# LayerNorm variance of the conformer branch computed in token blocks on 32-partition groups, then spread back with an extra PSUM unit

A Trainium2 kernel in raw Bass, reviewed for correctness before it was run.

## The reference

~~~python
import jax, jax.numpy as jnp
from jax import lax
import numpy as np
D_MODEL = 1024
BATCH = 1
SEQ = 512
DEPTH = 1
DEC_BATCH = 8
DEC_SEQ = 1
PAST_LEN = 4096
PAGE_SIZE = 128
W_CONF = D_MODEL // 2
CONF_K = 31
POOL_WINDOWS = (2, 4, 8, 16)
N_POOL_GROUPS = 4
W_POOL = D_MODEL // 2
POOL_GW = W_POOL // N_POOL_GROUPS
POOL_OUT_GW = D_MODEL // N_POOL_GROUPS
POOL_BUF = 15
W_SC = D_MODEL // 2
SC_K = 3
N_BRANCH = 3
SPLIT_SIZES = (W_CONF, W_CONF, W_POOL, W_SC, W_SC, W_SC, D_MODEL, D_MODEL, D_MODEL)
D_IN = 2 * W_CONF + W_POOL + 3 * W_SC + N_BRANCH * D_MODEL
N_GROUPS = 4
EXP_PER_GROUP = 4
N_EXPERTS = N_GROUPS * EXP_PER_GROUP
TOP_K_INNER = 2
D_FF_EXPERT = D_MODEL // 2
EPS = 1e-6
kernel_name = "hybrid_conv_pool_shortconv_hmoe_step"
def _rmsnorm(x, g):
    xf = x.astype(jnp.float32)
    y = xf * lax.rsqrt(jnp.mean(xf * xf, axis=-1, keepdims=True) + EPS)
    return (y * g.astype(jnp.float32)).astype(x.dtype)
def _layernorm(x, g, b):
    xf = x.astype(jnp.float32)
    mu = jnp.mean(xf, axis=-1, keepdims=True)
    var = jnp.mean(jnp.square(xf - mu), axis=-1, keepdims=True)
    y = (xf - mu) * lax.rsqrt(var + EPS)
    return (y * g.astype(jnp.float32) + b.astype(jnp.float32)).astype(x.dtype)
def _causal_dwconv(u, buf, w):
    k = w.shape[0]
    full = jnp.concatenate([buf.astype(u.dtype), u], axis=1)
    y = lax.conv_general_dilated(full, w.astype(u.dtype)[:, None, :], window_strides=(1,),
                                 padding='VALID', dimension_numbers=('NWC', 'WIO', 'NWC'),
                                 feature_group_count=u.shape[-1])
    return y, full[:, full.shape[1] - (k - 1):]
def _multiscale_pool(u, buf, pos0, pool_w, pool_scale):
    t = u.shape[1]
    full = jnp.concatenate([buf.astype(u.dtype), u], axis=1)
    fullf = full.astype(jnp.float32)
    cs = jnp.concatenate([jnp.zeros_like(fullf[:, :1]), lax.cumsum(fullf, axis=1)], axis=1)
    pos = pos0 + jnp.arange(t)
    off = POOL_BUF + 1
    outs = []
    for gi, w in enumerate(POOL_WINDOWS):
        sl = slice(gi * POOL_GW, (gi + 1) * POOL_GW)
        win_sum = cs[:, off:off + t, sl] - cs[:, off - w:off - w + t, sl]
        count = jnp.minimum(pos + 1, w).astype(jnp.float32)
        pooled = (win_sum / count[None, :, None]).astype(u.dtype) - u[..., sl]
        outs.append(jnp.einsum('btc,co->bto', pooled, pool_w[gi]))
    y = jnp.concatenate(outs, axis=-1) * pool_scale
    return y, full[:, full.shape[1] - POOL_BUF:]
def _mixer(h, buf_a, buf_b, buf_c, pos0, w_in, conf_dw, conf_dw_b, conf_ln_g, conf_ln_b,
           conf_pw, pool_w, pool_scale, sc_dw, sc_out, w_o):
    z = jnp.einsum('btd,de->bte', h, w_in)
    idx = [int(i) for i in np.cumsum(SPLIT_SIZES)[:-1]]
    a_val, a_gate, u_b, s_x, s_b, s_c, z_ga, z_gb, z_gc = jnp.split(z, idx, axis=-1)
    u_a = a_val * jax.nn.sigmoid(a_gate)
    v_a, nb_a = _causal_dwconv(u_a, buf_a, conf_dw)
    v_a = v_a + conf_dw_b
    y_a = jnp.einsum('btc,cd->btd', jax.nn.silu(_layernorm(v_a, conf_ln_g, conf_ln_b)), conf_pw)
    y_b, nb_b = _multiscale_pool(u_b, buf_b, pos0, pool_w, pool_scale)
    v_c, nb_c = _causal_dwconv(s_c * s_x, buf_c, sc_dw)
    y_c = jnp.einsum('btc,cd->btd', s_b * v_c, sc_out)
    m = jax.nn.sigmoid(z_ga) * y_a + jax.nn.sigmoid(z_gb) * y_b + jax.nn.sigmoid(z_gc) * y_c
    return jnp.einsum('btd,de->bte', m, w_o), nb_a, nb_b, nb_c
def _moe(h, rg, rg_b, re, re_b, w1, w3, w2):
    b, t, d = h.shape
    hf = h.reshape(b * t, d)
    gp = jax.nn.softmax((hf @ rg + rg_b).astype(jnp.float32), axis=-1)
    gidx = jnp.argmax(gp, axis=-1)
    gval = jnp.take_along_axis(gp, gidx[:, None], axis=1)[:, 0]
    el = (hf @ re + re_b).astype(jnp.float32).reshape(-1, N_GROUPS, EXP_PER_GROUP)
    sel = jnp.take_along_axis(el, gidx[:, None, None], axis=1)[:, 0]
    tv, ti = lax.top_k(jax.nn.softmax(sel, axis=-1), TOP_K_INNER)
    tv = tv / jnp.sum(tv, axis=-1, keepdims=True)
    w_inner = jnp.sum(jax.nn.one_hot(ti, EXP_PER_GROUP, dtype=jnp.float32) * tv[..., None], axis=1)
    comb = (jax.nn.one_hot(gidx, N_GROUPS, dtype=jnp.float32)[:, :, None]
            * (gval[:, None, None] * w_inner[:, None, :])).reshape(-1, N_EXPERTS).astype(h.dtype)
    y = jnp.zeros_like(hf)
    for e in range(N_EXPERTS):
        act = jax.nn.silu(hf @ w1[e]) * (hf @ w3[e])
        y = y + (act @ w2[e]) * comb[:, e:e + 1]
    return y.reshape(b, t, d)
def _run_group(x, c, st_a, st_b, st_c, pos0, P):
    new_a, new_b, new_c = [], [], []
    sc = jax.nn.silu(c)
    for l in range(DEPTH):
        mod = sc @ P['w_ada'][l] + P['b_ada'][l]
        sh1, s1, g1, sh2, s2, g2 = jnp.split(mod[:, None, :], 6, axis=-1)
        h = _rmsnorm(x, P['norm1_g'][l]) * (1 + s1) + sh1
        m, na, nb, nc = _mixer(h, st_a[l], st_b[l], st_c[l], pos0, P['w_in'][l], P['conf_dw'][l],
                               P['conf_dw_b'][l], P['conf_ln_g'][l], P['conf_ln_b'][l],
                               P['conf_pw'][l], P['pool_w'][l], P['pool_scale'][l],
                               P['sc_dw'][l], P['sc_out'][l], P['w_o'][l])
        x = x + g1 * m
        h = _rmsnorm(x, P['norm2_g'][l]) * (1 + s2) + sh2
        x = x + g2 * _moe(h, P['router_g'][l], P['router_g_b'][l], P['router_e'][l],
                          P['router_e_b'][l], P['exp_w1'][l], P['exp_w3'][l], P['exp_w2'][l])
        new_a.append(na); new_b.append(nb); new_c.append(nc)
    y = _rmsnorm(x, P['final_g'])
    return y, jnp.stack(new_a, 0), jnp.stack(new_b, 0), jnp.stack(new_c, 0)
def setup_inputs(seed: int = 0) -> dict:
    key = jax.random.key(seed)
    ks = jax.random.split(key, 32)
    f = jnp.float32
    nrm = lambda k, s, sc: jax.random.normal(k, s, f) * sc
    D = D_MODEL
    return {
        'x_prompt': nrm(ks[0], (BATCH, SEQ, D), 1.0),
        'x_sample': nrm(ks[1], (DEC_BATCH, DEC_SEQ, D), 1.0),
        'state_conf': nrm(ks[2], (DEPTH, DEC_BATCH, CONF_K - 1, W_CONF), 1.0),
        'state_pool': nrm(ks[3], (DEPTH, DEC_BATCH, POOL_BUF, W_POOL), 1.0),
        'state_sconv': nrm(ks[4], (DEPTH, DEC_BATCH, SC_K - 1, W_SC), 1.0),
        'c_prompt': nrm(ks[5], (BATCH, D), 1.0),
        'c_sample': nrm(ks[6], (DEC_BATCH, D), 1.0),
        'w_ada': nrm(ks[7], (DEPTH, D, 6 * D), 0.5 * D ** -0.5),
        'b_ada': nrm(ks[8], (DEPTH, 6 * D), 0.01),
        'norm1_g': 1.0 + nrm(ks[9], (DEPTH, D), 0.02),
        'norm2_g': 1.0 + nrm(ks[10], (DEPTH, D), 0.02),
        'final_g': 1.0 + nrm(ks[11], (D,), 0.02),
        'w_in': nrm(ks[12], (DEPTH, D, D_IN), D ** -0.5),
        'conf_dw': nrm(ks[13], (DEPTH, CONF_K, W_CONF), CONF_K ** -0.5),
        'conf_dw_b': nrm(ks[14], (DEPTH, W_CONF), 0.01),
        'conf_ln_g': 1.0 + nrm(ks[15], (DEPTH, W_CONF), 0.02),
        'conf_ln_b': nrm(ks[16], (DEPTH, W_CONF), 0.02),
        'conf_pw': nrm(ks[17], (DEPTH, W_CONF, D), W_CONF ** -0.5),
        'pool_w': nrm(ks[18], (DEPTH, N_POOL_GROUPS, POOL_GW, POOL_OUT_GW), POOL_GW ** -0.5),
        'pool_scale': 1.0 + nrm(ks[19], (DEPTH, D), 0.1),
        'sc_dw': nrm(ks[20], (DEPTH, SC_K, W_SC), SC_K ** -0.5),
        'sc_out': nrm(ks[21], (DEPTH, W_SC, D), W_SC ** -0.5),
        'w_o': nrm(ks[22], (DEPTH, D, D), D ** -0.5),
        'router_g': nrm(ks[23], (DEPTH, D, N_GROUPS), D ** -0.5),
        'router_g_b': nrm(ks[24], (DEPTH, N_GROUPS), 0.01),
        'router_e': nrm(ks[25], (DEPTH, D, N_EXPERTS), D ** -0.5),
        'router_e_b': nrm(ks[26], (DEPTH, N_EXPERTS), 0.01),
        'exp_w1': nrm(ks[27], (DEPTH, N_EXPERTS, D, D_FF_EXPERT), D ** -0.5),
        'exp_w3': nrm(ks[28], (DEPTH, N_EXPERTS, D, D_FF_EXPERT), D ** -0.5),
        'exp_w2': nrm(ks[29], (DEPTH, N_EXPERTS, D_FF_EXPERT, D), D_FF_EXPERT ** -0.5),
    }
def reference(x_prompt, x_sample, state_conf, state_pool, state_sconv, c_prompt, c_sample,
              w_ada, b_ada, norm1_g, norm2_g, final_g, w_in, conf_dw, conf_dw_b, conf_ln_g,
              conf_ln_b, conf_pw, pool_w, pool_scale, sc_dw, sc_out, w_o, router_g, router_g_b,
              router_e, router_e_b, exp_w1, exp_w3, exp_w2):
    P = dict(w_ada=w_ada, b_ada=b_ada, norm1_g=norm1_g, norm2_g=norm2_g, final_g=final_g,
             w_in=w_in, conf_dw=conf_dw, conf_dw_b=conf_dw_b, conf_ln_g=conf_ln_g,
             conf_ln_b=conf_ln_b, conf_pw=conf_pw, pool_w=pool_w, pool_scale=pool_scale,
             sc_dw=sc_dw, sc_out=sc_out, w_o=w_o, router_g=router_g, router_g_b=router_g_b,
             router_e=router_e, router_e_b=router_e_b, exp_w1=exp_w1, exp_w3=exp_w3, exp_w2=exp_w2)
    dt = x_prompt.dtype
    z_a = jnp.zeros((DEPTH, BATCH, CONF_K - 1, W_CONF), dt)
    z_b = jnp.zeros((DEPTH, BATCH, POOL_BUF, W_POOL), dt)
    z_c = jnp.zeros((DEPTH, BATCH, SC_K - 1, W_SC), dt)
    y_prompt, conf_p, pool_p, sconv_p = _run_group(x_prompt, c_prompt, z_a, z_b, z_c, 0, P)
    y_sample, conf_s, pool_s, sconv_s = _run_group(x_sample, c_sample, state_conf, state_pool,
                                                    state_sconv, PAST_LEN, P)
    return (y_prompt, y_sample, conf_p, conf_s, pool_p, pool_s, sconv_p, sconv_s)
_drawn_inputs = setup_inputs
def setup_inputs(seed=0):
    import zlib
    import numpy as np
    out = dict(_drawn_inputs(seed))
    spreads = {}
    factors = {'b_ada': 3.357,
     'final_g': 8.084,
     'conf_dw_b': 8.0,
     'conf_ln_g': 31.755,
     'conf_ln_b': 30.673,
     'pool_scale': 3.274,
     'router_g_b': 54.232,
     'router_e_b': 64.0,
     'norm2_g': 8.0}
    for name, (base, spread) in spreads.items():
        noise = np.random.default_rng([zlib.crc32(name.encode()), seed]).standard_normal(out[name].shape)
        drawn = base * np.exp(spread * noise) if base else spread * noise
        out[name] = __import__('jax').numpy.asarray(drawn.astype(out[name].dtype))
    for name, factor in factors.items():
        out[name] = (out[name] * factor).astype(out[name].dtype)
    return out
~~~

## The kernel before

This version passed the check below.

Parts that the change does not touch are left out, as marked.

~~~python
from contextlib import ExitStack
import numpy as np
import concourse.bass as bass
from concourse import mybir
ALU = mybir.AluOpType
ACT = mybir.ActivationFunctionType
AX = mybir.AxisListType
F32 = mybir.dt.float32
F32R = mybir.dt.float32r
BF16 = mybir.dt.bfloat16
I32 = mybir.dt.int32
P = 128
D = 1024
KD = D // P
NP = 512
ND = 8
NT = NP + ND
HT = NT // 2
NTILE = NP // P + 1
W = D // 2
KW = W // P
CK = 31
SK = 3
WINDOWS = (2, 4, 8, 16)
PB = 15
DIN = 6 * W + 3 * D
NG = 4
EG = 4
NE = NG * EG
FF = D // 2
KF = FF // P
EPS = 1e-6
COLS = 512
G_ADA = 6 * D // COLS
G_IN = DIN // COLS
RAW = 6
SPLIT = 4
QUARTER = 1024
TURN = 12
G_NAT = 2
G_HEAD = 4
G_GAP = 2
ITEMS = [("a", g) for g in range(G_NAT, G_HEAD)] + [("z", 0), ("z", 1)]
for _g in range(G_ADA - G_GAP - G_HEAD):
    ITEMS += [("a", G_HEAD + _g), ("z", 2 + _g)]
ITEMS += [("z", _g) for _g in range(2 + G_ADA - G_GAP - G_HEAD, G_IN)]
A_AT = {g: ITEMS.index(("a", g)) for g in range(G_NAT, G_ADA - G_GAP)}
Z_AT = [ITEMS.index(("z", g)) for g in range(G_IN)]
N_HEAD = 4 * (G_HEAD - G_NAT)
N_MIX = 4 * len(ITEMS)
N_APART = 2
C_LO = 32
N_WO = N_MIX + 9
N_EXP = N_WO + 8
MAX_TILES = NE + 2 * NT // P
LISTED = MAX_TILES + 1
CHOICES = 2 * NTILE
NR = NG + NE
END_EARLY = (0, 4)
END_ORDER = (0, 4, 1, 2, 3)
END_BANK = (6, 2, 0, 4, 6)
MERGE_ORDER = (4, 5, 6, 7, 0, 1, 2, 3)
R_TAPS, R_STAPS, R_CB, R_LG, R_LB, R_N1, R_PS = 0, 31, 34, 35, 36, 37, 39
R_BIAS = 41
N_PARAM = 45
def trunk_step(nc, x_prompt, x_sample, state_conf, state_pool, state_sconv, c_prompt, c_sample, w_ada,
               b_ada, norm1_g, norm2_g, final_g, w_in, conf_dw, conf_dw_b, conf_ln_g, conf_ln_b, conf_pw,
               pool_w, pool_scale, sc_dw, sc_out, w_o, router_g, router_g_b, router_e, router_e_b, exp_w1,
               exp_w3, exp_w2, y_prompt, y_sample, conf_p, conf_s, pool_p, pool_s, sconv_p, sconv_s):
    mod_dram = nc.dram_tensor("mod_rows", [ND + 1, 3 * D], F32, kind="Internal").ap()
    h2_dram = nc.dram_tensor("h2_rows", [NT, D], F32, kind="Internal").ap()
    y_dram = nc.dram_tensor("expert_rows", [MAX_TILES * P, D], F32, kind="Internal").ap()
    ctx = ExitStack()
    with ctx:
        def sb(name, shape, dt=F32):
            return ctx.enter_context(nc.sbuf_tensor(name, shape, dt))
        def sem(name):
            return ctx.enter_context(nc.semaphore(name))
# ... lines 79 to 116 left out
        ps = ctx.enter_context(nc.psum_tensor("ps", [P, 8, 512], F32))
# ... lines 118 to 147 left out
        def split_slot(n):
            return (n - (n > N_MIX)) % SPLIT
        def splits(n):
            return n + 1 - (n > N_MIX)
        x_in = carve(region_a, 0, NTILE, D)
# ... lines 153 to 164 left out
        sc2_dec = carve(region_a, 10240, D)
        n2b = carve(region_a, 11264, D)
        more_raw = [region_a[:, at:at + QUARTER] for at in range(7168, 12288, QUARTER)]
        mod = region_b[0:C_LO + 16, 0:2 * D]
        xnT = carve(region_b, 4280, KD, NP)
        nat_place = [region_b[:, at:at + QUARTER] for at in (2048, 3072, 8376, 9400, 10424, 11448, 12472)]
        nat_place.append(region_a[:, 9728:9728 + QUARTER])
        UA, UB, UC = CK - 1 + NT, PB + NT, SK - 1 + NT
        ua = carve(region_b, 0, KW, UA)
        va = carve(region_b, 2200, KW, NT)
        ub = carve(region_b, 4280, KW, UB)
        pooled = carve(region_b, 6420, KW, NT)
        uc = carve(region_b, 8500, KW, UC)
        sbr = carve(region_b, 10588, KW, NT)
        squares = carve(region_b, 0, KW, NT)
        rstdT = carve(region_b, 4280, NT)
        tail = carve(region_b, 8500, 3, W)[0:40]
        h2 = [carve(region_b, at, D) for at in (0, 1024, 6144)]
        h2T = carve(region_b, 2048, KD, P)
        t_row = carve(region_b, 3072, D)
        sq_row = carve(region_b, 4096, D)
        xg = carve(region_b, 5120, D)
        silu_t = carve(region_b, 7168, FF)
        act_t = carve(region_b, 7680, FF)
        y_t = carve(region_b, 8192, D)
        g1_dec = carve(region_b, 9216, D)
        sh2_dec = carve(region_b, 10240, D)
        g2_dec = carve(region_b, 11264, D)
        late_raw = [raw[:, (N_EXP - N_APART + c) % RAW, :] for c in range(6)]
        yg = [[carve(region_b, at + D * n, D) for n in range(2)] for at in (9216, 0, 5120)] + [late_raw[0:2], late_raw[2:4]]
        diag = late_raw[4][:, 0:6 * P].rearrange("p (a t) -> p a t", t=P)
# ... lines 196 to 253 left out
        scaleT_ready = sem("scaleT_ready")
        ssq_ready = sem("ssq_ready")
        root_ready = sem("root_ready")
        ms_ready = sem("ms_ready")
        xn_ready = sem("xn_ready")
        xT_done = sem("xT_done")
        xT_out = sem("xT_out")
        hT_sum = sem("hT_sum")
        z_done = sem("z_done")
        set_free = [sem(f"set_free{m}") for m in range(4)]
        z_dve = sem("z_dve")
        pads_ready = sem("pads_ready")
        conv_ready = sem("conv_ready")
        sq_ready = sem("sq_ready")
        sq_summed = sem("sq_summed")
        centred = sem("centred")
        branch_b = sem("branch_b")
        branch_c = sem("branch_c")
        normed = sem("normed")
        branch_a = sem("branch_a")
        sbr_hi_done = sem("sbr_hi_done")
        sbr_lo_done = sem("sbr_lo_done")
        va_hi_done = sem("va_hi_done")
        va_lo_done = sem("va_lo_done")
        mix_done = sem("mix_done")
        tail_ready = sem("tail_ready")
        merged = sem("merged")
        wo_done = sem("wo_done")
        t_ready = sem("t_ready")
        left_done = sem("left_done")
        sampled_ready = sem("sampled_ready")
# ... lines 285 to 359 left out
        in_row = carve(region_b, 3072 + P, NTILE * P).bitcast(BF16).rearrange("p (c s) -> p c s", s=P)
        onehot = routing(2, NTILE, NE)
        last_base = carve(region_b, route_at[0] - 2 * NTILE * NE, 1)
        last_row, is_last, share_part, slot_e = (carve(region_b, route_at[0] - 2 * NTILE * (NE - 1 - n), 2, NTILE) for n in range(4))
        assert route_at[0] <= 13500
        exp_in = (gdiff, col1[:, :, 4])
        exp_out = (exp_g, col1[:, :, 5])
        def rows(i):
            return P if i < NP // P else ND
        def halves(m):
            return ps[:, 2 * m:2 * m + 2, 0:HT]
        def split(ap):
            return ap.rearrange("p (h t) -> p h t", h=2)
        def z_complete(g, m):
            return (z_done, 3 * g + m + 1) if m < 3 else (quarter_used, 4 * Z_AT[g] + 4)
        def unit_done(n):
            if n < 12:
                return mix_done, n + 1
            t = n - 12
            return (mix_done, 12 + t // 2 + 1) if t % 2 == 0 else (quarter_used, splits(N_MIX + 1 + t // 2))
        row_loads = [
            (params[R_TAPS:R_TAPS + CK, :], conf_dw[0]),
            (params[R_STAPS:R_STAPS + SK, :], sc_dw[0]),
            (params[R_CB:R_CB + 1, :], conf_dw_b),
            (params[R_LG:R_LG + 1, :], conf_ln_g),
            (params[R_LB:R_LB + 1, :], conf_ln_b),
            (params[R_N1:R_N1 + 2, :], norm1_g.rearrange("a (h c) -> (a h) c", h=2)),
            (params[R_PS:R_PS + 2, :], pool_scale.rearrange("a (h c) -> (a h) c", h=2)),
            (params[R_BIAS:R_BIAS + 4, :], b_ada[0, 0:2 * D].rearrange("(h c) -> h c", h=4)),
        ]
        state_loads = [
            (sconv_raw[0:16, :], state_sconv[0].rearrange("s r c -> (s r) c")),
            (conf_raw[0:120, 0, :], state_conf[0, 0:4].rearrange("s r c -> (s r) c")),
            (conf_raw[0:120, 1, :], state_conf[0, 4:8].rearrange("s r c -> (s r) c")),
            (pool_raw[0:120, :], state_pool[0].rearrange("s r c -> (s r) c")),
# ... lines 395 to 397 left out
        def _(sp):
# ... lines 399 to 438 left out
            def free(n):
                if n - RAW == N_MIX:
                    sp.wait_ge(mix_done, 11)
                else:
                    sp.wait_ge(hi_done, splits(n - RAW))
                    sp.wait_ge(lo_done, splits(n - RAW))
            free(N_MIX)
            load(N_MIX, 4, pool_w[0].rearrange("g p n -> p g n"))
# ... lines 447 to 458 left out
            def turn_free(c, j):
                if j is not None:
                    sp.wait_ge(hi_done, TURN * j + (splits(N_EXP + c) - TURN))
                    sp.wait_ge(lo_done, TURN * j + (splits(N_EXP + c) - TURN))
                elif c < RAW:
# ... lines 464 to 526 left out
        def _(pe):
# ... lines 528 to 627 left out
            def z_quarter(g, q):
# ... lines 629 to 631 left out
                for m in range(4):
                    ms = slice(m * P, (m + 1) * P)
                    if q == 0:
                        pe.wait_ge(set_free[m], g + 1)
                        if m == 2 and g == 0:
                            turn_mod(3, 6, 0).then_inc(modT_done, 1)
# ... lines 638 to 649 left out
                    if q == 3 and m < 3:
                        mm.then_inc(z_done, 1)
                mm.then_inc(quarter_used, 1)
            for i in range(G_HEAD - G_NAT, len(ITEMS)):
                kind, g = ITEMS[i]
                if kind == "a":
                    pe.wait_ge(set_free[2], 1 + sum(at < i for at in Z_AT))
                    if g - G_HEAD < 3:
                        turn_states(g - G_HEAD)
# ... lines 659 to 663 left out
            unit = [0]
            def next_set():
                s = unit[0] % 4
                pe.wait_ge(set_free[s], 1 + G_IN + unit[0] // 4)
                unit[0] += 1
                return s
            def product(s, lhs, rhs, n):
                for k in range(n):
                    for h in range(2):
                        mm = pe.matmul(ps[:, 2 * s + h, 0:HT], lhs(k), rhs(k)[:, h * HT:(h + 1) * HT], start=(k == 0), stop=(k == n - 1))
                return mm.then_inc(mix_done, 1)
            def raw_weights(n, k):
                place, ready, count = raw_place(n)
# ... lines 677 to 680 left out
            s = next_set()
            for c in range(KW):
                pe.transpose(ps[0:38, 2 * s, c * P:(c + 1) * P], ua[:, c, UA - 38:UA], ident[:, :])
                t = pe.transpose(ps[0:23, 2 * s + 1, c * P:(c + 1) * P], ub[:, c, UB - 23:UB], ident[:, :])
            t.then_inc(mix_done, 1)
            s = next_set()
            pe.wait_ge(branch_c, KW)
            for c in range(KW):
                t = pe.transpose(ps[0:10, 2 * s, c * P:(c + 1) * P], uc[:, c, UC - 10:UC], ident[:, :])
            t.then_inc(mix_done, 1)
            pe.wait_ge(branch_b, len(WINDOWS))
            w = raw_weights(N_MIX, 4)
            for j in range(KD):
                g = j // 2
                product(next_set(), lambda k: w[:, g, (j % 2) * P:(j % 2 + 1) * P], lambda k: pooled[:, g, :], 1)
            pe.wait_ge(sq_summed, 1)
            product(next_set(), lambda k: ones_w[:, :], lambda k: squares[:, 0, :], 1)
            for t in range(2 * KD):
                n = N_MIX + 1 + t // 2
                if t == 0:
                    pe.wait_ge(sbr_lo_done, KW)
                if t % 2 == 0:
                    pe.wait_ge(lo_done, splits(n))
                s = next_set()
                w_h, w_l = split_weights(n, KW)
                for k in range(KW):
                    kk = k + (KW if t < KD else 0)
                    if t == KD:
                        pe.wait_ge(va_lo_done, k + 1)
                    for w, x, start, stop in ((w_h, hT_hi, k == 0, False), (w_h, hT_lo, False, False), (w_l, hT_hi, False, k == KW - 1)):
                        for h in range(2):
                            mm = pe.matmul(ps[:, 2 * s + h, 0:HT], w[:, k, (t % 2) * P:(t % 2 + 1) * P], x[:, kk, h * HT:(h + 1) * HT], start=start, stop=stop)
                mm.then_inc(unit_done(12 + t)[0], 1)
            def w_o_rows(i):
                return P if i < NTILE - 1 else C_LO + ND
            def w_o_part(out, i, q, k, w):
                n = rows(i)
                hi, lo = w
                kk = MERGE_ORDER[2 * q + k]
                if i == NTILE - 1:
                    pe.wait_ge(sampled_ready, 2 * q + k + 1)
                    x = cT[:, kk, 0:C_LO + ND]
                    pe.matmul(out, x, hi[:, k, :], start=(q == 0 and k == 0), stop=False)
                    return pe.matmul(out, x, lo[:, k, :], start=False, stop=(q == 3 and k == 1))
                x = (hT_hi[:, kk, i * P:i * P + n], hT_lo[:, kk, i * P:i * P + n])
                return three(out, x, (hi[:, k, :], lo[:, k, :]), q == 0 and k == 0, q == 3 and k == 1)
            for q in range(3):
                pe.wait_ge(lo_done, splits(N_WO + q))
                for k in range(2):
                    pe.wait_ge(m_lo_done, 2 * q + k + 1)
                    if q == k == 0:
                        for m in range(4):
                            pe.wait_ge(set_free[m], 1 + G_IN + 7)
                    for i in range(NTILE):
                        mm = w_o_part(ps[0:w_o_rows(i), i, :], i, q, k, split_weights(N_WO + q, 2))
                mm.then_inc(quarter_used, 1)
            pe.wait_ge(lo_done, splits(N_WO + 3))
            pe.wait_ge(m_lo_done, KD)
            for i in range(NTILE):
                for k in range(2):
                    mm = w_o_part(ps[0:w_o_rows(i), i, :], i, 3, k, split_weights(N_WO + 3, 2))
                mm.then_inc(left_done if i < NTILE - 1 else quarter_used, 1)
            def w_o_tile(i):
                if i >= 2:
                    pe.wait_ge(t_ready, i - 1)
                for q in range(4):
                    pe.wait_ge(lo_done, splits(N_WO + 4 + q))
                    for k in range(2):
                        mm = w_o_part(ps[0:w_o_rows(i), 5 + i % 2, :], i, q, k, split_weights(N_WO + 4 + q, 2))
                    if i == NTILE - 1:
                        mm.then_inc(quarter_used, 1)
                if i < NTILE - 1:
                    mm.then_inc(wo_done, 1)
            def router_turn(i):
                n = rows(i)
# ... lines 756 to 761 left out
            def router_logits(i):
                n = rows(i)
                pe.wait_ge(h2T_ready, i + 1)
                for k in range(KD):
                    mm = pe.matmul(ps[0:n, i, 0:NR], h2T[:, k, 0:n], wrouter[:, k, :], start=(k == 0), stop=(k == KD - 1))
                mm.then_inc(logit_done, 1)
            pe.wait_ge(ld_router, 64)
            gap_at = [0]
            def gap_products(count):
                for n in range(gap_at[0], gap_at[0] + count):
# ... lines 772 to 776 left out
                    if n % 2:
                        mm.then_inc(gap_used, 1)
                gap_at[0] += count
            for i in range(NTILE + 2):
# ... lines 781 to 921 left out
        def _(act):
# ... lines 923 to 998 left out
            for i in range(G_HEAD - G_NAT, len(ITEMS)):
# ... lines 1000 to 1004 left out
                for m in range(4):
# ... lines 1006 to 1008 left out
                    if g == 0:
                        act.activation(split(ua[:, m, CK - 1:UA]), halves(m), ACT.Copy).then_inc(set_free[m], 1)
                    elif g == 1:
                        if m >= 2:
                            act.wait_ge(z_dve, m - 1)
                        act.activation(split(sig[:, m % 2, :]), halves(m), ACT.Sigmoid).then_inc(set_free[m], 1)
                    elif g == 2:
                        act.activation(split(ub[:, m, PB:UB]), halves(m), ACT.Copy).then_inc(set_free[m], 1)
                    elif g == 3:
                        act.activation(split(uc[:, m, SK - 1:UC]), halves(m), ACT.Copy).then_inc(set_free[m], 1)
                    elif g == 4:
                        act.activation(split(sbr[:, m, :]), halves(m), ACT.Copy).then_inc(set_free[m], 1)
                    else:
                        act.activation(split(gates[:, 4 * (g - 6) + m, :]), halves(m), ACT.Sigmoid).then_inc(set_free[m], 1)
                for n in range(4 * i + 7, min(4 * i + 11, N_MIX)):
                    hi(n)
            act.wait_ge(quarter_used, splits(N_MIX - 1))
            for c in range(KW):
                act.wait_ge(branch_c, c + 1)
                act.activation(hT_hi[:, KW + c, :], sbr[:, c, :], ACT.Copy).then_inc(sbr_hi_done, 1)
            hi(N_MIX + 1)
            act.wait_ge(mix_done, 3)
            act.activation(tail[0:38, 0, :], ps[0:38, 2, :], ACT.Copy).then_inc(tail_ready, 1)
            act.activation(tail[0:23, 1, :], ps[0:23, 3, :], ACT.Copy).then_inc(set_free[1], 1)
            act.activation(tail[0:10, 2, :], ps[0:10, 4, :], ACT.Copy).then_inc(set_free[2], 1)
            act.wait_ge(centred, KW - 1)
            act.wait_ge(set_free[0], 1 + G_IN + 1)
            for c in range(KW):
                act.activation(squares[:, c, :], va[:, c, :], ACT.Square).then_inc(sq_ready, 1)
            act.wait_ge(tail_ready, 1)
            act.wait_ge(set_free[1], 1 + G_IN + 1)
            act.wait_ge(set_free[2], 1 + G_IN + 1)
            for n, (own, last, new_p, new_s) in enumerate(((CK - 1, CK - 2, conf_p, conf_s), (PB, PB - 1, pool_p, pool_s), (SK - 1, SK - 2, sconv_p, sconv_s))):
                act.dma_start(new_p[0, 0], tail[0:own, n, :]).then_inc(out_stored, 16)
                act.dma_start(new_s[0, :, last, :], tail[own:own + ND, n, :]).then_inc(out_stored, 16)
            for q in range(2, 5):
                hi(N_MIX + q)
            act.wait_ge(ms_ready, 2)
            act.activation(tmp_b[:, 0:NT], tmp_a[:, 0:NT], ACT.Sqrt).then_inc(root_ready, 1)
            for c in range(KW + 1):
                if c < KW:
                    act.wait_ge(normed, c + 1)
                    act.activation(va[:, c, :], va[:, c, :], ACT.Silu, bias=pT[:, c, R_LB:R_LB + 1], scale=pT[:, c, R_LG:R_LG + 1]).then_inc(branch_a, 1)
                if c:
                    act.wait_ge(branch_a, c)
                    act.activation(hT_hi[:, c - 1, :], va[:, c - 1, :], ACT.Copy).then_inc(va_hi_done, 1)
            for q in range(5, 9):
                hi(N_MIX + q)
            for p, j in enumerate(MERGE_ORDER):
                act.wait_ge(merged, KD + p + 1)
                if p == 4:
                    act.wait_ge(*unit_done(27))
                act.activation(hT_hi[:, j, :], gates[:, KD + j, :], ACT.Copy).then_inc(m_hi_done, 1)
                if p in (0, 2, 3):
                    hi(N_WO + (p + 1) // 2)
            hi(N_WO + 3)
            act.wait_ge(m_lo_done, KD)
            act.wait_ge(mod_stored, 16)
            for n, dst in enumerate((G1, SH2, SC2)):
                act.dma_start(bvec[:, dst, :], mod_dram[ND, n * D:(n + 1) * D].partition_broadcast(P)).then_inc(ld_bcast, 16)
            act.dma_start(n2b, norm2_g[0].partition_broadcast(P)).then_inc(ld_bcast, 16)
            act.dma_start(bvec[:, FG, :], final_g.partition_broadcast(P)).then_inc(ld_bcast, 16)
            act.wait_ge(out_stored, 16 * 9)
            for n, dst in enumerate((g1_dec, sh2_dec, sc2_dec)):
                act.dma_start(dst[0:ND, :], mod_dram[0:ND, n * D:(n + 1) * D]).then_inc(ld_dec, 16)
            for i in range(NP // P):
                act.dma_start(x1[:, i, :], x_prompt[0, i * P:(i + 1) * P, :]).then_inc(ld_x, 16)
            act.dma_start(x1[0:ND, 4, :], x_sample.rearrange("b t d -> (b t) d")).then_inc(ld_x, 16)
            for q in range(4, 8):
                hi(N_WO + q)
            def his(first, end, j=None):
                for c in range(first, end):
                    hi(N_EXP + c, j)
# ... lines 1082 to 1085 left out
            def root_of(i):
                n = rows(i)
                act.wait_ge(ms_ready, 3 + i)
                act.activation(sums[0:n, 2, i:i + 1], sums[0:n, 1, i:i + 1], ACT.Sqrt).then_inc(root_ready, 1)
            def store_h2(i):
                n = rows(i)
# ... lines 1092 to 1123 left out
            def silu_tile(j):
                act.wait_ge(quarter_used, TURN * j + splits(N_EXP - 1))
                act.wait_ge(act_ready, j)
                act.activation(silu_t, ps[:, 0, :], ACT.Silu).then_inc(silu_ready, 1)
# ... lines 1128 to 1130 left out
            def y_out(jm, used):
                act.wait_ge(quarter_used, used)
                act.wait_ge(y_stored, jm * 16 + 1)
                act.activation(split(y_t), ps[:, 4:6, :], ACT.Copy).then_inc(y_out_done, 1)
            def y_store(jn, jm):
                act.wait_ge(y_out_done, jn + 1)
# ... lines 1137 to 1177 left out
            act.wait_ge(from_last_done, 1)
            act.wait_ge(lo_done, TURN * last + splits(N_EXP + 5))
            act.activation(from_last[:, 0:NP], ps[:, 0, :], ACT.Copy).then_inc(from_last_ready, 1)
            act.activation(from_last[:, NP:], ps[:, 2, 0:P], ACT.Copy).then_inc(from_last_ready, 1)
            def scale_first(i):
                n = rows(i)
                act.wait_ge(yg_ready[END_EARLY.index(i)][0], 16)
                act.activation(yg[i][0][0:n, :], yg[i][0][0:n, :], ACT.Copy, scale=share_part[0:n, 0, i:i + 1]).then_inc(yg_scaled, 1)
            act.wait_ge(lo_done, TURN * last + splits(N_EXP + 4))
            act.wait_ge(slots_ready, 1)
            scale_first(0)
            for i in range(1, 4):
                for k in range(2):
                    act.activation(diag[:, 2 * (i - 1) + k, :], ident[:, :], ACT.Copy, scale=share_part[:, k, i:i + 1]).then_inc(diag_ready, 1)
            scale_first(4)
            act.wait_ge(quarter_used, TURN * last + splits(N_EXP + 11))
            act.wait_ge(y_stored, 16 * last + 1)
            for h in range(2):
# ... lines 1196 to 1203 left out
            def end_root(p):
                t = END_ORDER[p]
                act.wait_ge(ms_ready, 2 + NTILE + p)
                act.activation(sums[:, 2, NTILE + t:NTILE + t + 1], sums[:, 1, NTILE + t:NTILE + t + 1], ACT.Sqrt).then_inc(root_ready, 1)
            end_square(0)
            end_square(1)
            act.wait_ge(ms_ready, 3 + NTILE)
            act.activation(sums[:, 2, NTILE:2 * NTILE:4], sums[:, 1, NTILE:2 * NTILE:4], ACT.Sqrt).then_inc(root_ready, 1)
            for p in range(2, NTILE):
                end_square(p)
# ... lines 1214 to 1216 left out
        def _(pool):
            pool.memset(ident[:, :], 0.0).then_inc(pool_chain, 1)
            pool.memset(before[:, :], 1.0).then_inc(pool_chain, 1)
            pool.memset(ones_w[:, :], 1.0 / W).then_inc(pool_chain, 1)
            pool.memset(ones16[:, :], 1.0).then_inc(pool_chain, 1)
            pool.iota(tok_id[:, :], [[0, 1]], base=0, channel_multiplier=1).then_inc(pool_chain, 1)
            pool.iota(tile_no[:, :], [[1, LISTED + 1]], base=0, channel_multiplier=0).then_inc(pool_chain, 1)
            pool.iota(slot_no[:, :], [[1, P]], base=0, channel_multiplier=0).then_inc(pool_chain, 1)
            pool.wait_ge(pool_chain, 7)
            pool.affine_select(out=ident[:, :], in_=ident[:, :], compare_op=ALU.not_equal, fill=1.0, base=0,
                               pattern=[[-1, P]], channel_multiplier=1).then_inc(const_ready, 1)
            pool.affine_select(out=before[:, :], in_=before[:, :], compare_op=ALU.is_gt, fill=0.0, base=0,
                               pattern=[[1, P]], channel_multiplier=-1).then_inc(const_ready, 1)
            def branch_rest(first, branch, hi_ready, signal):
                for c in range(KW):
                    pool.wait_ge(hi_ready, c + 1)
                    pool.tensor_tensor(hT_lo[:, first + c, :], branch[:, c, :], hT_hi[:, first + c, :].bitcast(F32), ALU.subtract).then_inc(signal, 1)
            pool.wait_ge(set_free[0], 1 + 1)
            pool.memset(zeros, 0.0).then_inc(pool_chain, 1)
            pool.wait_ge(pool_chain, 8)
            for t in range(NE, MAX_TILES):
                pool.dma_start(y_dram[t * P:(t + 1) * P, :], zeros).then_inc(y_zeroed, 16)
            branch_rest(KW, sbr, sbr_hi_done, sbr_lo_done)
            branch_rest(0, va, va_hi_done, va_lo_done)
            pool.wait_ge(gap_prepared, 1)
            for p, j in enumerate(MERGE_ORDER):
                pool.wait_ge(m_lo_done, p + 1)
                pool.tensor_copy(cT[:, j, 0:ND], hT_hi[:, j, NP:NT])
                pool.tensor_copy(cT[:, j, C_LO:C_LO + ND], hT_lo[:, j, NP:NT]).then_inc(sampled_ready, 1)
            for p in range(3):
                pool.wait_ge(h2_stored[p], 16 * ((NTILE + 2 - p) // 3))
            def gather(j):
                pool.wait_ge(slot_idx_ready, j + 1)
                pool.sem_inc(gather_free, 1)
                pool.indirect_dma_start(xg, None, h2_dram, bass.IndirectOffsetOnAxis(ap=slot_idx[:, :], axis=0)).then_inc(xg_ready, 16)
# ... lines 1252 to 1275 left out
            for i in (0, 4, 1, 2, 3):
                n = rows(i)
                if i == 4:
                    pool.wait_ge(lo_done, TURN * last + splits(N_EXP + 3))
                    pool.sem_inc(gather_free, 1)
                for k in range(2):
# ... lines 1282 to 1284 left out
        def _(dve):
            steps = [0]
            def link(ins, signal=None, value=0):
# ... lines 1288 to 1290 left out
                dve.wait_ge(dve_step if signal is None else signal, steps[0] if signal is None else value)
            def rsqrt(ms, root, out, tmp, n_root):
                dve.wait_ge(root_ready, n_root)
                link(dve.reciprocal(out, root))
                link(dve.tensor_tensor(tmp, out, out, ALU.mult))
# ... lines 1296 to 1305 left out
            for t in range(NTILE):
                dve.tensor_copy(tok_parts[0:rows(t), t, 1:2], tok_id[0:rows(t), 0:1])
            def rest(out, whole, first):
                return dve.tensor_tensor(out, whole, first.bitcast(F32), ALU.subtract)
            def lo(n, turn=None):
# ... lines 1311 to 1440 left out
            def pooling(g):
                w = WINDOWS[g]
                dve.wait_ge(set_free[g], 1 + 3)
                src, n = ub[:, g, 0:PB + NP], 1
                for dst in (tmp_a, tmp_b, tmp_a, tmp_b)[:g + 1]:
# ... lines 1446 to 1456 left out
            def times_s_c():
                for m in range(4):
                    dve.wait_ge(*z_complete(5, m))
                    dve.wait_ge(set_free[m], 1 + 5)
                    dve.tensor_tensor(split(uc[:, m, SK - 1:UC]), halves(m), split(uc[:, m, SK - 1:UC]), ALU.mult).then_inc(set_free[m], 1)
            def short_conv(m):
                dve.wait_ge(set_free[m], 1 + 6)
                tap = [pT[:, m, R_STAPS + t:R_STAPS + t + 1] for t in range(SK)]
                acc = tmp_a[:, 0:NP]
# ... lines 1466 to 1497 left out
            link(dve.tensor_tensor(tmp_a[:, 0:NT], va[:, 2, :], va[:, 3, :], ALU.add))
            dve.tensor_tensor(tmp_b[:, 0:NT], tmp_b[:, 0:NT], tmp_a[:, 0:NT], ALU.add).then_inc(conv_ready, 1)
            dve.wait_ge(mix_done, 1)
            for c in range(KW):
                s = dve.tensor_tensor(split(va[:, c, :]), split(va[:, c, :]), halves(0), ALU.subtract)
                s.then_inc(centred if c < KW - 1 else set_free[0], 1)
            def unit(n):
                dve.wait_ge(*unit_done(n))
                return n % 4
            def free_at(n):
                return 1 + G_IN + n // 4 + 1
            def add_squares():
                dve.wait_ge(sq_ready, KW)
                link(dve.tensor_tensor(squares[:, 2, :], squares[:, 2, :], squares[:, 3, :], ALU.add))
                dve.tensor_tensor(squares[:, 0, :], squares[:, 0, :], squares[:, 2, :], ALU.add).then_inc(sq_summed, 1)
            for j in range(KD):
                s = unit(3 + j)
                dve.scalar_tensor_tensor(split(gates[:, KD + j, :]), halves(s), pT[:, j % 4, R_PS + j // 4:R_PS + j // 4 + 1], split(gates[:, KD + j, :]), ALU.mult, ALU.mult).then_inc(set_free[s], 1)
                if j == 2:
                    dve.wait_ge(sq_ready, 2)
                    link(dve.tensor_tensor(squares[:, 0, :], squares[:, 0, :], squares[:, 1, :], ALU.add))
                elif j == 4:
                    lo(N_MIX + 1)
                    add_squares()
            s = unit(11)
            link(dve.tensor_scalar(split(tmp_b[:, 0:NT]), halves(s), EPS, None, ALU.add), set_free[s], free_at(11))
            dve.tensor_copy(tmp_a[:, 0:NT], tmp_b[:, 0:NT]).then_inc(ms_ready, 1)
            dve.wait_ge(ms_ready, 2)
            lo(N_MIX + 2)
            rsqrt(tmp_a[:, 0:NT], tmp_b[:, 0:NT], rstdT, tmp_b[:, 0:NT], 2)
            lo(N_MIX + 3)
            def merged_rest(p):
                dve.wait_ge(m_hi_done, p + 1)
                j = MERGE_ORDER[p]
                rest(hT_lo[:, j, :], gates[:, KD + j, :], hT_hi[:, j, :]).then_inc(m_lo_done, 1)
            def merge(t):
                first, j = (2 * KD, t) if t < KD else (0, MERGE_ORDER[t - KD])
                s = unit(12 + t)
                tmp = (tmp_a, tmp_b)[t % 2][:, 0:NT]
                link(dve.tensor_tensor(split(tmp), halves(s), split(gates[:, first + j, :]), ALU.mult), set_free[s], free_at(12 + t))
                dve.tensor_tensor(gates[:, KD + j, :], gates[:, KD + j, :], tmp, ALU.add).then_inc(merged, 1)
            for c in range(KW):
                if c in (0, 3):
                    merge(c // 3)
                dve.tensor_tensor(va[:, c, :], va[:, c, :], rstdT, ALU.mult).then_inc(normed, 1)
            lo(N_MIX + 4)
            for t in range(2, 2 * KD):
                merge(t)
                if KD < t <= KD + 4:
                    merged_rest(t - KD - 1)
                if t >= 3 and t % 2:
                    lo(N_MIX + 4 + t // 2)
            for p in range(4, KD):
                merged_rest(p)
            lo(N_WO + 3)
            dve.wait_ge(merged, 2 * KD)
            for r in range(4):
                dve.memset(rank4[:, r:r + 1], 4.0 - r)
            for pad in (tiles16, scan_a, scan_b):
                dve.memset(pad[:, 0:8], 0.0)
# ... lines 1558 to 1566 left out
            dve.wait_ge(ld_router, 64)
            def los(first, end, j=None):
                for c in range(first, end):
                    lo(N_EXP + c, j)
# ... lines 1571 to 1574 left out
            def row_rsqrt(i, col, n_root):
                n = rows(i)
                ms, root, out = (sums[0:n, r, col:col + 1] for r in (1, 2, 3))
                dve.wait_ge(root_ready, n_root)
                link(dve.reciprocal(out, root))
                link(dve.scalar_tensor_tensor(root, out, ms, out, ALU.mult, ALU.mult))
# ... lines 1581 to 1589 left out
            def residual_left(i):
                n = rows(i)
                dve.wait_ge(*((left_done, i + 1) if i < NTILE - 1 else (quarter_used, splits(N_WO + 3))))
                part = t_row[0:n, 0:COLS]
                link(dve.tensor_tensor(part, ps[0:n, i, :], gate1(i)[:, 0:COLS], ALU.mult))
# ... lines 1595 to 1598 left out
            def residual_right(i):
                n = rows(i)
                dve.wait_ge(*((wo_done, i + 1) if i < NTILE - 1 else (quarter_used, splits(N_WO + 7))))
                part = t_row[0:n, COLS:D]
                if i == NTILE - 1:
# ... lines 1604 to 1837 left out
_INS = ['x_prompt', 'x_sample', 'state_conf', 'state_pool', 'state_sconv', 'c_prompt', 'c_sample', 'w_ada', 'b_ada',
# ... lines 1839 to 1841 left out
_OUTS = [(1, NP, D), (ND, 1, D), (1, 1, CK - 1, W), (1, ND, CK - 1, W), (1, 1, PB, W), (1, ND, PB, W),
         (1, 1, SK - 1, W), (1, ND, SK - 1, W)]
def kernel(**inputs):
# ... lines 1845 to 1848 left out
    for name in _INS:
        a = np.ascontiguousarray(inputs[name])
        arrays[f"in_{name}_dram"] = a
        args.append(nc.dram_tensor(f"in_{name}_dram", a.shape, mybir.dt.from_np(a.dtype), kind="ExternalInput").ap())
    for i, shape in enumerate(_OUTS):
        args.append(nc.dram_tensor(f"out_{i}_dram", shape, F32, kind="ExternalOutput").ap())
# ... lines 1855 to 1858 left out
~~~

## The change

The mean of squares used to be replicated on all 128 partitions, so the square root and reciprocal steps ran over 520 columns of identical rows. The change gives each 32-partition block a quarter of the tokens (130 columns), using four accumulating matmuls with a sliding `block_mean` weight. The rsqrt chain then runs on `[128, 130]`. Four matmuls with a broadcast identity column spread the result back to all partitions in a new PSUM unit, `SPREAD = 14`, and DVE multiplies `va` by it straight from PSUM.

~~~diff
--- before.py
+++ after.py
@@ -55,8 +55,11 @@
 MAX_TILES = NE + 2 * NT // P
 LISTED = MAX_TILES + 1
 CHOICES = 2 * NTILE
 NR = NG + NE
+BLOCK = 32
+SHARE = NT * BLOCK // P
+SPREAD = 14
 END_EARLY = (0, 4)
 END_ORDER = (0, 4, 1, 2, 3)
 END_BANK = (6, 2, 0, 4, 6)
 MERGE_ORDER = (4, 5, 6, 7, 0, 1, 2, 3)
@@ -176,8 +179,9 @@
         pooled = carve(region_b, 6420, KW, NT)
         uc = carve(region_b, 8500, KW, UC)
         sbr = carve(region_b, 10588, KW, NT)
         squares = carve(region_b, 0, KW, NT)
+        block_mean = region_b[:, 12700:12700 + 2 * P - BLOCK]
         rstdT = carve(region_b, 4280, NT)
         tail = carve(region_b, 8500, 3, W)[0:40]
         h2 = [carve(region_b, at, D) for at in (0, 1024, 6144)]
         h2T = carve(region_b, 2048, KD, P)
@@ -265,8 +269,9 @@
         pads_ready = sem("pads_ready")
         conv_ready = sem("conv_ready")
         sq_ready = sem("sq_ready")
         sq_summed = sem("sq_summed")
+        block_root = sem("block_root")
         centred = sem("centred")
         branch_b = sem("branch_b")
         branch_c = sem("branch_c")
         normed = sem("normed")
@@ -371,13 +376,17 @@
         def split(ap):
             return ap.rearrange("p (h t) -> p h t", h=2)
         def z_complete(g, m):
             return (z_done, 3 * g + m + 1) if m < 3 else (quarter_used, 4 * Z_AT[g] + 4)
+        def gate_unit(t):
+            return 12 + t + (12 + t >= SPREAD)
         def unit_done(n):
             if n < 12:
                 return mix_done, n + 1
-            t = n - 12
-            return (mix_done, 12 + t // 2 + 1) if t % 2 == 0 else (quarter_used, splits(N_MIX + 1 + t // 2))
+            if n == SPREAD:
+                return mix_done, 13 + (SPREAD - 12 + 1) // 2
+            t = n - 12 - (n > SPREAD)
+            return (mix_done, 12 + t // 2 + 1 + (n > SPREAD)) if t % 2 == 0 else (quarter_used, splits(N_MIX + 1 + t // 2))
         row_loads = [
             (params[R_TAPS:R_TAPS + CK, :], conf_dw[0]),
             (params[R_STAPS:R_STAPS + SK, :], sc_dw[0]),
             (params[R_CB:R_CB + 1, :], conf_dw_b),
@@ -692,14 +701,26 @@
             w = raw_weights(N_MIX, 4)
             for j in range(KD):
                 g = j // 2
                 product(next_set(), lambda k: w[:, g, (j % 2) * P:(j % 2 + 1) * P], lambda k: pooled[:, g, :], 1)
+            pe.wait_ge(sbr_lo_done, KW)
             pe.wait_ge(sq_summed, 1)
-            product(next_set(), lambda k: ones_w[:, :], lambda k: squares[:, 0, :], 1)
+            s = next_set()
+            for b in range(P // BLOCK):
+                mm = pe.matmul(ps[:, 2 * s, 0:SHARE], block_mean[:, P - BLOCK * (b + 1):2 * P - BLOCK * (b + 1)], squares[:, 0, b * SHARE:(b + 1) * SHARE],
+                               start=(b == 0), stop=(b == P // BLOCK - 1))
+            mm.then_inc(mix_done, 1)
+            def spread_root():
+                s = next_set()
+                pe.wait_ge(block_root, 1)
+                for b in range(P // BLOCK):
+                    out = ps[:, 2 * s + b // 2, (b % 2) * SHARE:(b % 2 + 1) * SHARE]
+                    mm = pe.matmul(out, ident[:, b * BLOCK:b * BLOCK + 1].broadcast_to([P, P]), rstdT[:, 0:SHARE], start=True, stop=True)
+                mm.then_inc(mix_done, 1)
             for t in range(2 * KD):
                 n = N_MIX + 1 + t // 2
-                if t == 0:
-                    pe.wait_ge(sbr_lo_done, KW)
+                if t == SPREAD - 12:
+                    spread_root()
                 if t % 2 == 0:
                     pe.wait_ge(lo_done, splits(n))
                 s = next_set()
                 w_h, w_l = split_weights(n, KW)
@@ -709,9 +730,9 @@
                         pe.wait_ge(va_lo_done, k + 1)
                     for w, x, start, stop in ((w_h, hT_hi, k == 0, False), (w_h, hT_lo, False, False), (w_l, hT_hi, False, k == KW - 1)):
                         for h in range(2):
                             mm = pe.matmul(ps[:, 2 * s + h, 0:HT], w[:, k, (t % 2) * P:(t % 2 + 1) * P], x[:, kk, h * HT:(h + 1) * HT], start=start, stop=stop)
-                mm.then_inc(unit_done(12 + t)[0], 1)
+                mm.then_inc(unit_done(gate_unit(t))[0], 1)
             def w_o_rows(i):
                 return P if i < NTILE - 1 else C_LO + ND
             def w_o_part(out, i, q, k, w):
                 n = rows(i)
@@ -1043,12 +1064,12 @@
                 act.dma_start(new_s[0, :, last, :], tail[own:own + ND, n, :]).then_inc(out_stored, 16)
             for q in range(2, 5):
                 hi(N_MIX + q)
             act.wait_ge(ms_ready, 2)
-            act.activation(tmp_b[:, 0:NT], tmp_a[:, 0:NT], ACT.Sqrt).then_inc(root_ready, 1)
+            act.activation(tmp_b[:, 0:SHARE], tmp_a[:, 0:SHARE], ACT.Sqrt).then_inc(root_ready, 1)
             for c in range(KW + 1):
                 if c < KW:
-                    act.wait_ge(normed, c + 1)
+                    act.wait_ge(*((normed, c + 1) if c < KW - 1 else (set_free[SPREAD % 4], 1 + G_IN + SPREAD // 4 + 1)))
                     act.activation(va[:, c, :], va[:, c, :], ACT.Silu, bias=pT[:, c, R_LB:R_LB + 1], scale=pT[:, c, R_LG:R_LG + 1]).then_inc(branch_a, 1)
                 if c:
                     act.wait_ge(branch_a, c)
                     act.activation(hT_hi[:, c - 1, :], va[:, c - 1, :], ACT.Copy).then_inc(va_hi_done, 1)
@@ -1056,9 +1077,9 @@
                 hi(N_MIX + q)
             for p, j in enumerate(MERGE_ORDER):
                 act.wait_ge(merged, KD + p + 1)
                 if p == 4:
-                    act.wait_ge(*unit_done(27))
+                    act.wait_ge(*unit_done(gate_unit(2 * KD - 1)))
                 act.activation(hT_hi[:, j, :], gates[:, KD + j, :], ACT.Copy).then_inc(m_hi_done, 1)
                 if p in (0, 2, 3):
                     hi(N_WO + (p + 1) // 2)
             hi(N_WO + 3)
@@ -1232,8 +1253,11 @@
                     pool.wait_ge(hi_ready, c + 1)
                     pool.tensor_tensor(hT_lo[:, first + c, :], branch[:, c, :], hT_hi[:, first + c, :].bitcast(F32), ALU.subtract).then_inc(signal, 1)
             pool.wait_ge(set_free[0], 1 + 1)
             pool.memset(zeros, 0.0).then_inc(pool_chain, 1)
+            pool.memset(block_mean[:, 0:P - BLOCK], 0.0)
+            pool.memset(block_mean[:, P - BLOCK:P], 1.0 / W)
+            pool.memset(block_mean[:, P:], 0.0)
             pool.wait_ge(pool_chain, 8)
             for t in range(NE, MAX_TILES):
                 pool.dma_start(y_dram[t * P:(t + 1) * P, :], zeros).then_inc(y_zeroed, 16)
             branch_rest(KW, sbr, sbr_hi_done, sbr_lo_done)
@@ -1519,28 +1543,30 @@
                 elif j == 4:
                     lo(N_MIX + 1)
                     add_squares()
             s = unit(11)
-            link(dve.tensor_scalar(split(tmp_b[:, 0:NT]), halves(s), EPS, None, ALU.add), set_free[s], free_at(11))
-            dve.tensor_copy(tmp_a[:, 0:NT], tmp_b[:, 0:NT]).then_inc(ms_ready, 1)
+            link(dve.tensor_scalar(tmp_b[:, 0:SHARE], ps[:, 2 * s, 0:SHARE], EPS, None, ALU.add), set_free[s], free_at(11))
+            dve.tensor_copy(tmp_a[:, 0:SHARE], tmp_b[:, 0:SHARE]).then_inc(ms_ready, 1)
             dve.wait_ge(ms_ready, 2)
             lo(N_MIX + 2)
-            rsqrt(tmp_a[:, 0:NT], tmp_b[:, 0:NT], rstdT, tmp_b[:, 0:NT], 2)
+            rsqrt(tmp_a[:, 0:SHARE], tmp_b[:, 0:SHARE], rstdT[:, 0:SHARE], tmp_b[:, 0:SHARE], 2)
+            dve.sem_inc(block_root, 1)
             lo(N_MIX + 3)
             def merged_rest(p):
                 dve.wait_ge(m_hi_done, p + 1)
                 j = MERGE_ORDER[p]
                 rest(hT_lo[:, j, :], gates[:, KD + j, :], hT_hi[:, j, :]).then_inc(m_lo_done, 1)
             def merge(t):
                 first, j = (2 * KD, t) if t < KD else (0, MERGE_ORDER[t - KD])
-                s = unit(12 + t)
+                s = unit(gate_unit(t))
                 tmp = (tmp_a, tmp_b)[t % 2][:, 0:NT]
-                link(dve.tensor_tensor(split(tmp), halves(s), split(gates[:, first + j, :]), ALU.mult), set_free[s], free_at(12 + t))
+                link(dve.tensor_tensor(split(tmp), halves(s), split(gates[:, first + j, :]), ALU.mult), set_free[s], free_at(gate_unit(t)))
                 dve.tensor_tensor(gates[:, KD + j, :], gates[:, KD + j, :], tmp, ALU.add).then_inc(merged, 1)
             for c in range(KW):
                 if c in (0, 3):
                     merge(c // 3)
-                dve.tensor_tensor(va[:, c, :], va[:, c, :], rstdT, ALU.mult).then_inc(normed, 1)
+                s = unit(SPREAD)
+                dve.tensor_tensor(split(va[:, c, :]), split(va[:, c, :]), halves(s), ALU.mult).then_inc(normed if c < KW - 1 else set_free[s], 1)
             lo(N_MIX + 4)
             for t in range(2, 2 * KD):
                 merge(t)
                 if KD < t <= KD + 4:
~~~

## The check

The check is the build for the chip, then a run in the instruction-level simulator with its race detector on. The run must end, and the outputs must be finite and agree with the reference within bounds. The ways it can end:

A. it passes
B. a data race: two accesses to the same memory (SBUF, PSUM or DRAM) that nothing orders, a PSUM bank conflict among them
C. a semaphore race: a wait that different increments can meet, or an increment or clear that is not ordered with a wait and can change what the wait sees
D. deadlock or hang: instructions wait on each other for ever, whether the build finds the cycle, the simulator stops, or the run times out
E. NaN or inf turns up in an output or on the way
F. wrong values: finite, but they differ from the reference by more than the check allows
G. a read of memory that was never written or still holds another tile's data, or an access out of bounds
H. the build refuses the kernel: no space, an operand or instruction that the hardware rules do not allow, or a check of the builder such as low-precision accumulation
I. the chip stops the program with an error

## The review, before the run

The riskiest part is the PSUM unit ring. A new unit goes into the middle of it, so every later unit moves to another set.

**Unit numbering.** Units 0–11 are unchanged and unit 14 is the spread. Gates t=0,1 are units 12,13, and t=2..15 are units 15..28.
- `mix_done` reaches 12 after unit 11, 13 after t=0, 14 after the spread and 15 after t=2. `unit_done` gives the same values.
- Odd t still signals `quarter_used`, and `gate_unit` is used on both PE and DVE.
- ACT's wait before overwriting `hT_hi` was updated to `gate_unit(2 * KD - 1)`.

**End of the ring.** There are now 29 units, not 28.
- Set 0 holds units 0,4,...,28, which is eight units. Its final release is therefore `1 + G_IN + 8`.
- Unit 28 is t=15. `merge(15)` reads `halves(0)`, which is banks 0 and 1.
- The w_o phase still has `pe.wait_ge(set_free[m], 1 + G_IN + 7)` for all four sets.
- For sets 1–3 that covers units 25–27. For set 0 it covers only unit 24, and `next_set` already required that value before unit 28 began.

The next PE write to bank 0 is `w_o_part(ps[0:w_o_rows(i), i, :], ...)` with i=0, followed by bank 1 with i=1. Other waits that might order it after `merge(15)`:
- `lo_done` at `splits(N_WO)`: `lo(N_MIX + 4 + t // 2)` reaches N_MIX+9 at t=11, before `merge(15)`.
- `m_lo_done >= 1`: `merged_rest(0)` runs at t=9.
- `set_free[3]`: released by `merge(14)`.
- `sampled_ready`: waited on only for i=4, after banks 0 and 1 are written.

None of these follows `merge(15)`. PE can finish unit 28 and start w_o into bank 0 while DVE is still reading it. That is an unordered PSUM write against a read, in the same bank and partitions. In the old numbering units 24–27 ended the four sets, and 7 was exact.

**Spread and deadlock.**
- The spread needs set 2 free from unit 10, plus `block_root`. DVE gives both before it waits on unit 14.
- Unit 18 waits for set 2, which the c=3 multiply releases. ACT waits for that same release at `1 + G_IN + 4`.
- No cycle found.

**`dve.sem_inc(block_root, 1)`.** This is a sequencer instruction, so it is safe only behind a wait that covers the last step of `rsqrt` or an explicit drain. The visible steps use `link`, which waits. The tail is not shown but most likely does the same.

**`block_mean`.**
- It occupies columns 12700–12924; `sbr` ends at 12668. It overlaps an early `nat_place` quarter (12472–13496). PE consumes that quarter before z group 0, and the memset follows `set_free[0] >= 2`.
- The memsets carry no increment. PE waits for `sbr_lo_done`, set by later Pool work. The `cT` copies already rely on this in-order pattern.
- Slices for b=0..3 start at 96, 64, 32 and 0, putting 1/W on output partitions 32b..32b+31. Correct.

**Layout.** SHARE is 130 and HT is 260. Spread block b lands in bank b//2 at column (b%2)*130, which matches `split`. Each spread matmul starts fresh and accumulates nothing, so clearing the bank's written-bits for the second half does no harm.

**Numerics.** All 128 rows of `rstdT[:, 0:SHARE]` are written and finite, so the zero weights bring in no NaN. The one-hot product preserves the value closely.

**Build.** The zero-step stationary operand from `broadcast_to` is the only unusual operand. It stays within a row and is fp32.

The least trustworthy place is the unchanged `1 + G_IN + 7` wait before the w_o products.

Chances: A 7%, B 82%, C 3%, D 2%, E 1%, F 2%, G 1%, H 2%, I 0%.

Forecast: B.

## The result

The version failed with a data race.

~~~text
PsumBankConflict: PSUM bank conflict (core 0): DVE READ(ps) and the earlier PE WRITE(ps) both use PSUM bank 0, partitions 0-31, and nothing orders them: the earlier instruction is PE instruction #2985 and engine DVE is only synchronized with PE instructions through #2982. Two engines may not access one 2048-byte PSUM bank within the same 32-partition quadrant at the same time, reads included and whether or not their bytes overlap (here partitions 0-127 on PE and 0-127 on DVE): the bank is one single-ported RAM per partition and the hardware does not arbitrate. On trn2 the NEFF runs to completion and NRT reports TRAINIUM_NC_ERROR_TYPE_PSUM_COLLISION (NRT_EXEC_COMPLETED_WITH_ERR, code 1004), a colliding read can return corrupted data and a colliding Activation or DVE write is mostly dropped; measured for every pairing of a PE write, an Activation read or write and a DVE read or write in one block, clean across quadrants and across banks. Order the two with a semaphore wait, or put them on different banks. (neuron-cc's scheduler fences such pairs, in a pass concourse does not run; Tile serializes the accesses to each PSUM bank.)
Prior Instruction I-4109 :  PE Matmult out=[dt.float32@ps_set:[[4096, 128], [1, 512]]] in=[dt.float32r@w_hi_set:[[4096, 128], [1, 512]], dt.float32r@hT_lo_set+2080:[[4160, 128], [1, 128]]] start_tensor_calc=False stop_tensor_calc=False tile_size=(128, 128) tile_position=(0, 0) 
Current Instruction I-6952 : DVE TensorTensor wait:S[quarter_used]>=88 out=[dt.float32@tmp_b_set:[[535, 128], [1, 520]]] in=[dt.float32@ps_set:[[4096, 128], [512, 2], [1, 260]], dt.float32@region_a_set+1560:[[12480, 128], [1, 520]]] op=AluOpType.mult  update:S[set_free0]++1
~~~

## The repair

A later version passed the same check. Against the failing version:

~~~diff
--- before.py
+++ after.py
@@ -745,19 +745,19 @@
                     return pe.matmul(out, x, lo[:, k, :], start=False, stop=(q == 3 and k == 1))
                 x = (hT_hi[:, kk, i * P:i * P + n], hT_lo[:, kk, i * P:i * P + n])
                 return three(out, x, (hi[:, k, :], lo[:, k, :]), q == 0 and k == 0, q == 3 and k == 1)
             for q in range(3):
                 pe.wait_ge(lo_done, splits(N_WO + q))
                 for k in range(2):
                     pe.wait_ge(m_lo_done, 2 * q + k + 1)
                     if q == k == 0:
                         for m in range(4):
-                            pe.wait_ge(set_free[m], 1 + G_IN + 7)
+                            pe.wait_ge(set_free[m], 1 + G_IN + 7 + (m == 0))
                     for i in range(NTILE):
                         mm = w_o_part(ps[0:w_o_rows(i), i, :], i, q, k, split_weights(N_WO + q, 2))
                 mm.then_inc(quarter_used, 1)
             pe.wait_ge(lo_done, splits(N_WO + 3))
             pe.wait_ge(m_lo_done, KD)
             for i in range(NTILE):
                 for k in range(2):
                     mm = w_o_part(ps[0:w_o_rows(i), i, :], i, 3, k, split_weights(N_WO + 3, 2))
                 mm.then_inc(left_done if i < NTILE - 1 else quarter_used, 1)
~~~

## Why

**The fault.** The change added unit `SPREAD = 14` to a ring of four PSUM sets, but one wait that drains the ring kept its old literal count. That wait, unchanged by the diff, stands in front of the w_o products:

`pe.wait_ge(set_free[m], 1 + G_IN + 7)`

`next_set` hands out sets by `unit[0] % 4`, and `unit(n)` on DVE agrees with `n % 4`. Before the change the units were 0 to 27, exactly seven per set. A final count of `1 + G_IN + 7` = 20 (`G_IN` is 12) then meant that every unit had been released.

After the change the gates t = 2..15 become units 15..28. Unit 28 is t = 15 and falls in set 0, which now has eight units: 0, 4, ..., 28. Its final release takes `set_free[0]` to 21, as `free_at(28)` also says. The value 20 is already reached when unit 24 is released, and `next_set` required that value before unit 28 began. For set 0 the wait therefore orders nothing new. For sets 1 to 3 it covers units 25, 26 and 27.

**Order of events.**
- PE finishes unit 28 and increments `quarter_used`.
- `merge(15)` on DVE waits for that increment, then reads `halves(0)`, which is banks 0 and 1.
- PE meanwhile goes on to w_o. `lo_done` was satisfied after `merge(11)`, `m_lo_done >= 1` after `merge(9)`, and `set_free[3]` by `merge(14)`. Nothing before the first w_o write waits for `merge(15)`.
- PE writes `ps[0:w_o_rows(i), i, :]` with i = 0, which is bank 0.

**Match with the message.** `N_MIX` is 80, so `unit_done(28)` gives `quarter_used` >= 88, the wait on the DVE instruction. Its PSUM input starts at offset 0 with two runs of 260 at step 512, the shape of `halves(0)`. Its SBUF input is at `region_a_set+1560`, which fits row 3 of `gates` (3 × 520), since `MERGE_ORDER[7]` is 3, provided `gates` starts region_a. It writes `tmp_b` and increments `set_free0`. All this is `merge(15)`.

The PE instruction reads `hT_lo_set+2080`, row 4 of `hT_lo`. `MERGE_ORDER[0]` is 4, so this is w_o at q = 0, k = 0, with columns 0 to 127 for i = 0. DVE was synchronised with PE only through #2982, and the write is #2985.

**The repair.** One line changes, to `1 + G_IN + 7 + (m == 0)`. For set 0 PE now waits for 21. Only the `then_inc` on the first instruction of `merge(15)` supplies that, after it has read both banks. The wait stands before the loop over `i`, so the bank 1 write at i = 1 is ordered as well, although the tool named only bank 0. This cures the fault: it adds the missing edge from reader to next writer. It makes no cycle, because `merge(15)` needs only PE work that comes earlier in code order.

No other line differs between the failing and the passing version. The block matmuls, `block_mean`, its memsets without increments, `dve.sem_inc(block_root, 1)` and the broadcast weights stand as they were, and that version passed the same check.

**Not settled.** The run stopped at the conflict, so it does not show whether the outputs would have been wrong. Nor does it show a report for bank 1.

## On a chip

Yes, when the timing lets the two accesses meet: the Trainium skill's PSUM page says that the hardware does not arbitrate a PE write against a VectorE read in one bank and quadrant, that it raises a collision error with the run completing as 1004, and that the colliding read mostly gets wrong data. Even without a same-cycle collision, by the code an early w_o product overwrites the gate sums in bank 0 before `merge(15)` has read them. No chip run is shown, so how often this would happen is open.

## The review in hindsight

The forecast B and its cause were both right. The deciding step was to follow the inserted unit to the end of the ring: "There are now 29 units, not 28", and "Set 0 holds units 0,4,...,28, which is eight units". The review compared that with the unchanged `1 + G_IN + 7` and saw that `next_set` had already required the value. It then checked `lo_done`, `m_lo_done`, `set_free[3]` and `sampled_ready` in turn and found that none follows `merge(15)`. The tool's two instructions are the pair it named.

One flaw lies beside the main line. "PE consumes that quarter before z group 0", about the `nat_place` overlap of `block_mean`, is stated flatly, though no printed line shows that consumption. It should have been marked as assumed, as was done for the tail of `rsqrt`. The passing version keeps that code, so nothing turned on it.

## What to carry to other kernels

When a step is inserted into a round-robin ring of buffers, recompute every wait that drains the ring, above all those with a literal count in lines that the diff leaves alone. Divide the new total by the number of slots: if there is a remainder, some slots have one more release than others, and a count that fits the others is too low for them. Check also whether the drain wait asks for more than the slot's last user already required before it started. If it does not, it orders nothing after that user, and another engine may still be reading the bank.
